# A change to a kernel

A Trainium2 kernel in raw Bass. Each change is traced through the code before it is run; then its result is given, and at the end why.

## The inputs

From the reference program:

~~~python
D_MODEL = 2048
BATCH = 1
SEQ = 256
DEPTH = 1
DEC_BATCH = 8
DEC_SEQ = 1
PAST_LEN = 256
PAGE_SIZE = 128
MIX_WIDTH = D_MODEL
ATT_WIDTH = MIX_WIDTH // 2
CONV_WIDTH = MIX_WIDTH - ATT_WIDTH
V_DIM = 128
N_ATT_HEADS = ATT_WIDTH // V_DIM
QK_HALF = V_DIM // 2
QK_DIM = 2 * QK_HALF
CONV_K = 3
N_GROUPS = 4
EXPERTS_PER_GROUP = 8
N_EXPERTS = N_GROUPS * EXPERTS_PER_GROUP
TOP_K = 2
D_EXPERT = D_MODEL // 4
MOE_BLOCK = 128
Q_BLOCK = 128
EPS = 1e-6
IN_COLS = 3 * ATT_WIDTH + 3 * CONV_WIDTH
kernel_name = "hybrid_diffattn_shortconv_hiermoe_step"
_drawn_inputs = setup_inputs
def setup_inputs(seed: int = 0) -> dict:
    key = jax.random.key(seed)
    ks = jax.random.split(key, 26)
    f32 = jnp.float32
    def nrm(k, shape, scale):
        return jax.random.normal(k, shape, f32) * scale
    n_pages = PAST_LEN // PAGE_SIZE
    n_used = DEC_BATCH * n_pages
    n_pool = n_used + max(1, n_used // 4)
    page_table = jax.random.permutation(ks[5], n_pool)[:n_used].reshape(DEC_BATCH, n_pages).astype(jnp.int32)
    return {
        "x_prompt": nrm(ks[0], (BATCH, SEQ, D_MODEL), 1.0),
        "x_sample": nrm(ks[1], (DEC_BATCH, DEC_SEQ, D_MODEL), 1.0),
        "cache_k": nrm(ks[2], (DEPTH, n_pool, PAGE_SIZE, N_ATT_HEADS, QK_DIM), 1.0),
        "cache_v": nrm(ks[3], (DEPTH, n_pool, PAGE_SIZE, N_ATT_HEADS, V_DIM), 1.0),
        "state_conv": nrm(ks[4], (DEPTH, DEC_BATCH, CONV_K - 1, CONV_WIDTH), 1.0),
        "page_table": page_table,
        "norm_mix": 1.0 + nrm(ks[6], (DEPTH, D_MODEL), 0.02),
        "w_in": nrm(ks[7], (DEPTH, D_MODEL, IN_COLS), D_MODEL ** -0.5),
        "g_q": 1.0 + nrm(ks[8], (DEPTH, QK_HALF), 0.02),
        "g_k": 1.0 + nrm(ks[9], (DEPTH, QK_HALF), 0.02),
        "lam_q1": nrm(ks[10], (DEPTH, QK_HALF), 0.1),
        "lam_k1": nrm(ks[11], (DEPTH, QK_HALF), 0.1),
        "lam_q2": nrm(ks[12], (DEPTH, QK_HALF), 0.1),
        "lam_k2": nrm(ks[13], (DEPTH, QK_HALF), 0.1),
        "g_sub": 1.0 + nrm(ks[14], (DEPTH, V_DIM), 0.02),
        "conv_w": nrm(ks[15], (DEPTH, CONV_K, CONV_WIDTH), CONV_K ** -0.5),
        "w_out": nrm(ks[16], (DEPTH, MIX_WIDTH, D_MODEL), MIX_WIDTH ** -0.5),
        "norm_ffn": 1.0 + nrm(ks[17], (DEPTH, D_MODEL), 0.02),
        "w_router_group": nrm(ks[18], (DEPTH, D_MODEL, N_GROUPS), D_MODEL ** -0.5),
        "b_router_group": nrm(ks[19], (DEPTH, N_GROUPS), 0.01),
        "w_router_expert": nrm(ks[20], (DEPTH, D_MODEL, N_EXPERTS), D_MODEL ** -0.5),
        "b_router_expert": nrm(ks[21], (DEPTH, N_EXPERTS), 0.01),
        "w_gate": nrm(ks[22], (DEPTH, N_EXPERTS, D_MODEL, D_EXPERT), D_MODEL ** -0.5),
        "w_up": nrm(ks[23], (DEPTH, N_EXPERTS, D_MODEL, D_EXPERT), D_MODEL ** -0.5),
        "w_down": nrm(ks[24], (DEPTH, N_EXPERTS, D_EXPERT, D_MODEL), D_EXPERT ** -0.5),
    }
def setup_inputs(seed=0):
    import zlib
    import numpy as np
    out = dict(_drawn_inputs(seed))
    spreads = {}
    factors = {'g_q': 3.228,
     'lam_q1': 5.193,
     'g_sub': 8.403,
     'b_router_group': 4.504,
     'b_router_expert': 26.83,
     'norm_ffn': 4.018}
    for name, (base, spread) in spreads.items():
        noise = np.random.default_rng([zlib.crc32(name.encode()), seed]).standard_normal(out[name].shape)
        drawn = base * np.exp(spread * noise) if base else spread * noise
        out[name] = __import__('jax').numpy.asarray(drawn.astype(out[name].dtype))
    for name, factor in factors.items():
        out[name] = (out[name] * factor).astype(out[name].dtype)
    return out
~~~

## The kernel

This version passes the check below. Parts that the changes do not touch are left out, as marked.

~~~python
from contextlib import ExitStack
import concourse.bass as bass
from concourse import mybir
F32 = mybir.dt.float32
I32 = mybir.dt.int32
ALU = mybir.AluOpType
ACT = mybir.ActivationFunctionType
AX = mybir.AxisListType
P = 128
D = 2048
KT = D // P
SEQ = 256
NB = 8
T = SEQ + NB
TT = 3
H = 8
HD = 128
HALF = HD // 2
# ... lines 19 to 36 left out
EG = 4
C = P // EG
NG = NE // EG
PASS_SLOTS = NE * C
MAXPASS = -(-T // C)
UPE = 6
UPG = UPE * EG
RG = 8
RE = RG + NE
FRONT = ([("q", u) for u in range(4)] + [("k", u) for u in range(4)] + [("v", u) for u in range(4)]
         + [("C", 0), ("X", 0), ("B", 0), ("QB", 0), ("KP", 0), ("KP", 1),
            ("C", 1), ("X", 1), ("B", 1), ("QB", 1), ("KP", 2),
            ("C", 2), ("X", 2), ("B", 2), ("KP", 3),
            ("C", 3), ("X", 3), ("B", 3)]
         + [("VP", u) for u in range(4)] + [("W", u) for u in range(8)])
NFRONT = len(FRONT)
COLUMN = {"q": 0, "k": ATT, "v": 2 * ATT, "B": 3 * ATT, "C": 3 * ATT + CONV, "X": 3 * ATT + 2 * CONV}
# ... lines 54 to 64 left out
CONSTS = [("ident", P), ("ones", P), ("eps", 1), ("slope", 1), ("neg_c1", 1), ("c0", 1), ("kth", MAXPASS), ("token", NB),
          ("fold", C), ("blk", P), ("sel", H * NB), ("dist", SEQ), ("kpos", PAST)]
# ... lines 67 to 78 left out
STEPS = [(t, j) for j in range(EG) for t in (0, 2, 1)]
# ... lines 80 to 86 left out
MIX_BANKS = {s: (4, 5, 6, 7) for s in STEPS}
MIX_BANKS.update({(2, j): (2,) for j in range(EG)})
MIX_BANKS[(1, EG - 1)] = (0, 1, 3, 4)
Y_ORDER = [(0, g) for g in range(4)] + [(1, g) for g in range(4)] + [(2, 0), (2, 1), None, (2, 2), (2, 3)]
Y_BANKS = (4, 1, 2, 0)
NY = 12
# ... lines 93 to 105 left out
def build(nc, ins, outs):
    ctx = ExitStack()
    with ctx:
# ... lines 109 to 113 left out
        xa = sb("xa", [P, TT, D])
        bc = sb("bc", [P, 2 * KT * T])
# ... lines 116 to 123 left out
        bank = [ctx.enter_context(nc.psum_tensor(f"bank{i}", [P, 512], F32)) for i in range(8)]
# ... lines 125 to 131 left out
        ident = const("ident")
        hT = bc[:, 0:KT * T].rearrange("p (k t) -> p k t", t=T)
        qkT = bc[:, KT * T:].rearrange("p (k t) -> p k t", t=T)
        vrow = xa[:, 0, :].rearrange("p (t c) -> p t c", t=2)
        qrows = xa[0:NB, 0, 0:ATT]
        tmp = xa[:, 1:3, :].rearrange("p a n -> p (a n)")
# ... lines 138 to 152 left out
        pvrows = xa[:, 0, 0:ATT]
# ... lines 154 to 177 left out
        gffn = gains[:, :]
# ... lines 179 to 187 left out
        xs16 = xa[:, 2, 0:P]
# ... lines 189 to 194 left out
        h2s = bc[0:NB, y0:y0 + D]
        sel = bc[:, y0 + 2048:y0 + 2432].rearrange("p (t s) -> p t s", t=TT)
# ... lines 197 to 205 left out
        xeT = [bc[:, 512 * i:512 * i + 512].rearrange("p (k s) -> p k s", k=KT) for i in range(2)]
        ye = bc[:, 1024:1536]
        xrow = bc[:, 1536:2048]
        hidden = bc[C:2 * C, 2048:2560]
        second = [late("tri"), late("pad")[:, 0:P], const("blk")]
        catf = cat[:, :, :].rearrange("p k t -> p (k t)")
        h2 = catf[:, 0:2 * D].rearrange("p (t d) -> p t d", t=2)
# ... lines 213 to 314 left out
        h2_ready = sem("h2_ready")
        xa_ready = sem("xa_ready")
# ... lines 317 to 328 left out
        sel_ready = sem("sel_ready")
        gate_ready = sem("gate_ready")
        gathered = sem("gathered")
        xrow_copied = sem("xrow_copied")
        xe_T = sem("xe_T")
        xe_ready = sem("xe_ready")
# ... lines 335 to 351 left out
        xs_moved = sem("xs_moved")
# ... lines 353 to 378 left out
        def _(sp):
# ... lines 380 to 382 left out
            for t in range(2):
                sp.dma_start(xa[:, t, :], xp[t]).then_inc(x_in[t], 16)
            for n, (kind, u) in enumerate(FRONT):
                s = slot_of(n)
                if n == 0:
                    w0 = w_in[:, :, COLUMN[kind]:COLUMN[kind] + UC]
                    to = ring[:, s, :].rearrange("p (k c) -> p k c", k=KT)
                    sp.dma_start(to[:, 0:KT // 2, :], w0[:, 0:KT // 2, :]).then_inc(w0_half, 16)
                    sp.dma_start(to[:, KT // 2:, :], w0[:, KT // 2:, :]).then_inc(slot_full[s], 16)
# ... lines 392 to 420 left out
            wg = ins["w_gate"].rearrange("l (g j) (p k) f -> (l g) p j (k f)", j=EG, k=KT)
            wu = ins["w_up"].rearrange("l (g j) (p k) f -> (l g) p j (k f)", j=EG, k=KT)
            wd = ins["w_down"].rearrange("l (g j) (p k) d -> (l g) p j (k d)", j=EG, k=FC)
            def stream_unit(g, j, i, s):
                half = i % 2
                src = (wg, wu, wd)[i // 2][bass.ds(g, 1), :, j, half * UNIT:(half + 1) * UNIT].rearrange("o p n -> p (o n)")
                sp.dma_start(ring[:, s, :], src).then_inc(slot_full[s], 16)
            def expert_used(m, it):
                j, i = divmod(m, UPE)
                if i in (0, 2):
                    sp.wait_ge(unit_used, it * (2 * EG) + (2 * j + i // 2 + 1))
                else:
                    sp.wait_ge({1: g_done, 3: u_done, 4: down_half, 5: down_done}[i], it * EG + (j + 1))
            def group(g, it):
                for j in range(EG):
                    for i in range(UPE):
                        m = j * UPE + i
                        s = slot_of(NFRONT + m)
                        expert_used(m - SLOTS, it)
# ... lines 440 to 460 left out
            last = EG - 1
            def added(step, n):
                sp.wait_ge(mix_added, every + (ADDS_BY[step] + n))
            for t in range(2):
                for n in range(4):
                    added((t, last), n - 3)
                    cols = slice(512 * n, 512 * n + 512)
                    sp.dma_start(y[t][:, cols], xa[:, t, cols]).then_inc(y_stored, 16)
# ... lines 469 to 473 left out
        def _(pe):
# ... lines 475 to 478 left out
            for t in range(2):
                pe.wait_ge(x_in[t], 16)
                for g in range(4):
                    if t == 1 and g == 3:
                        pe.wait_ge(xT_dve, 1)
                    for kk in range(4):
                        k = 4 * g + kk
                        m = pe.transpose(bank[(X0_BANKS, X1_BANKS)[t][g]][:, kk * P:(kk + 1) * P], xa[:, t, k * P:(k + 1) * P], ident)
# ... lines 487 to 489 left out
            pe.transpose(bank[7][:, 0:nr], rawrows[0:nr, 0:P], ident[0:nr, 0:nr])
            pe.transpose(bank[7][:, P:2 * P], rawrows[:, P:2 * P], ident)
            pe.wait_ge(x_in[2], 16)
            pe.transpose(bank[7][:, 2 * P:3 * P], xs16, ident).then_inc(raw_T, 1)
# ... lines 494 to 501 left out
            def bank_free(n):
# ... lines 503 to 506 left out
                s, value = {"q": (qk_ready, i + 1), "k": (qk_ready, H + i + 1), "v": (v_copied, i + 1),
                            "C": (c_copied, i + 1), "X": (u_ready, i + 1), "B": (conv_ready, i + 1),
# ... lines 509 to 543 left out
            def rows(t):
# ... lines 545 to 551 left out
                if t >= H:
                    for i in range(2):
                        pe.transpose(bank[4][:, i * P:i * P + P], src[:, i * P:i * P + P], ident)
                pe.transpose(bank[4][0:NB, 2 * P:3 * P], src[:, SEQ:T], ident).then_inc(rows_T, 1)
# ... lines 556 to 560 left out
            def head_scores(h):
# ... lines 562 to 564 left out
                for q0, q1, b0 in ((P, SEQ, 0), (0, P, SEQ)):
                    for c in range(2):
                        half = slice(c * HALF, (c + 1) * HALF)
                        m = pe.matmul(bank[5 + c][:, b0:b0 + q1], qkT[half, h, q0:q1], qkT[half, H + h, 0:q1],
                                      start=True, stop=True)
                m.then_inc(scores, 1)
            def head_turn(h):
# ... lines 572 to 574 left out
                pe.transpose(bank[7][:, 0:P], diff[:, 2 * P:3 * P], ident)
                pe.transpose(bank[7][:, P:2 * P], diff[:, 0:P], ident)
                pe.transpose(bank[7][:, 2 * P:3 * P], diff[:, P:2 * P], ident).then_inc(diff_T, 1)
# ... lines 578 to 583 left out
            def sample_rows():
                pe.wait_ge(page_sum, NPAGES)
                pe.wait_ge(biased, H)
                for g in range(NPG):
                    pe.transpose(bank[5][:, g * PAGE:(g + 1) * PAGE],
                                 keysc[:, g, :, :, :].rearrange("p c h b -> p (c h b)"), ident)
                pe.wait_ge(self_ready, 1)
                pe.matmul(bank[6][:, 0:1], selfqk, const("ones")[:, 0:1], start=True, stop=True).then_inc(s_T, 1)
            def sample_keys():
                pe.wait_ge(s_probs, 1)
                for g in range(NPG):
                    pe.matmul(bank[6][:, g * H * NB:(g + 1) * H * NB], rowsc[:, g * PAGE:(g + 1) * PAGE], const("sel"),
                              start=True, stop=True)
                pe.matmul(bank[6][:, 2 * H * NB:3 * H * NB], const("ones"), selfsel, start=True, stop=True).then_inc(s_pair, 1)
            def sample_pv():
                pe.wait_ge(s_pair_copied, 2)
                pe.wait_ge(rows_out, 3 * H)
                for r in range(2):
                    for u in (2 * r, 2 * r + 1):
                        arrived(pe, ("VP", u))
                    for g in range(NPG):
                        for half in range(2):
                            for x in range(4):
                                b = 4 * r + x
                                page = ((b % 2) * NPG + g) * ATT + half * 512
                                m = pe.matmul(bank[4 + half][C * x:C * (x + 1), :], pairw[:, g, b, :],
                                              ring[:, front_at[("VP", b // 2)][0], page:page + 512],
                                              start=r == 0 and g == 0, stop=r == 1 and g == NPG - 1, skip_group_check=True)
                    m.then_inc(s_pv, 2)
            def sample_pick():
                pe.wait_ge(s_pv_copied, 2)
                pe.wait_ge(o_rooted, H)
                pick = ident.rearrange("p (j r h) -> p h r j", j=4, h=H)
# ... lines 617 to 645 left out
            pe.transpose(bank[5][0:(2 + NB) * CT, 0:P], stash, ident).then_inc(stash_T, 1)
            def router_products(j):
# ... lines 648 to 651 left out
                to = (bank[6][0:RE, 0:T], bank[7][64:64 + RE, 0:T])[j % 2]
                pe.matmul(to, wrv[:, j, :], yT[:, j, :], start=j < 2, stop=j >= KT - 2, skip_group_check=True
                          ).then_inc(router, 1)
            turned = [0]
            def y_turn(at):
                t, g = at
                n = P if t < 2 else NB
                to = bank[Y_BANKS[turned[0] % 4]]
                if turned[0] == 0:
                    pe.wait_ge(o_rooted, H + 1)
                if turned[0] >= 4:
                    pe.wait_ge(h2_ready, turned[0] - 3)
                for k in range(4):
                    m = pe.transpose(to[0:n, k * P:(k + 1) * P], yT[:, 4 * g + k, t * P:t * P + n], ident)
# ... lines 666 to 672 left out
            def keep_busy(n):
                for _ in range(n):
                    pe.matmul(bank[7][:, 0:P], ident, ident, start=True, stop=True)
            router_products(KT - 2)
            router_products(KT - 1)
            pe.wait_ge(sq_added, KT - 1)
            for t in range(TT):
                n = P if t < 2 else NB
                m = pe.matmul(bank[3][0:n, P + t:P + t + 1], sacc[:, t * P:t * P + n], const("ones")[:, 0:1], start=True, stop=True)
            m.then_inc(sums2, 1)
            pe.wait_ge(logits_copied, 1)
            pe.wait_ge(stash_out, 1)
            for t in range(TT):
                n = P if t < 2 else NB
                m = pe.transpose(bank[5][0:n, t * RE:(t + 1) * RE], logitsT[:, t * P:t * P + n], ident[64:64 + RE, 64:64 + RE])
            m.then_inc(logits_T, 1)
            for at in Y_ORDER:
                if at is not None:
                    y_turn(at)
                    continue
                pe.wait_ge(assigned, 1)
                pe.wait_ge(late_in, 16)
                pe.matmul(bank[3][:, 0:4 * NE], late("tri"), both4, start=True, stop=False,
                          skip_group_check=True)
                pe.wait_ge(assigned, 2)
# ... lines 698 to 715 stand in the diff
                            lhs, rhs = sel[:, t, j * C:(j + 1) * C], h2[:, t, cols]
                        else:
                            lhs, rhs = sel[0:NB, t, j * C:(j + 1) * C], h2s[:, cols]
                        m = pe.matmul(bank[4][c * C:(c + 1) * C, :], lhs, rhs, start=t == 0, stop=t == TT - 1, skip_group_check=True)
# ... lines 720 to 734 stand in the diff
                with pe.Fori(0, NG) as g:
                    it = r * NG + g
                    def weights(j, i):
                        m = j * UPE + i
                        s = slot_of(NFRONT + m)
                        before = sum(slot_of(NFRONT + x) == s for x in range(m + 1))
                        pe.wait_ge(slot_full[s], it * (16 * UPG // SLOTS) + (front_total[s] + 16 * before))
                        return ring[:, s, :]
                    def unit_products(j, b, i):
                        w = weights(j, 2 * b + i).rearrange("p (k f) -> p k f", f=F)
                        for x in range(8):
                            k, c = 8 * i + x, x % 4
                            m = pe.matmul(bank[b][c * C:(c + 1) * C, :], xeT[j % 2][:, (k % 4) * 4 + k // 4, :], w[:, x, :],
                                          start=i == 0 and x < 4, stop=i == 1 and x >= 4, skip_group_check=True)
                        m.then_inc((unit_used, (g_done, u_done)[b])[i], 1)
                    def fold(e):
                        pe.wait_ge(g_copied, e + 1)
                        pe.wait_ge(u_copied, e + 1)
                        pe.matmul(bank[3][0:C, :], const("fold"), g_sb, start=True, stop=True, skip_group_check=True)
                        pe.matmul(bank[3][C:2 * C, :], const("fold"), u_sb, start=True, stop=True, skip_group_check=True
                                  ).then_inc(folded, 1)
                    def turn_hidden(e):
                        for c in range(FC):
                            m = pe.transpose(bank[3][:, c * C:(c + 1) * C], hidden[:, c::FC], ident[C:2 * C, C:2 * C])
                        m.then_inc(hidden_T, 1)
                    def down(j, i):
                        w = weights(j, 4 + i).rearrange("p (c d) -> p c d", c=FC // 2)
                        for c in range(FC // 2):
                            for n in range(4):
                                m = pe.matmul(bank[2][n * C:(n + 1) * C, :], actT[:, i * FC // 2 + c, :], w[:, c, n * 512:(n + 1) * 512],
                                              start=i == 0 and c == 0, stop=i == 1 and c == FC // 2 - 1, skip_group_check=True)
                        m.then_inc((down_half, down_done)[i], 1)
                    def adds_done(step, n=0):
                        pe.wait_ge(mix_added, it * NADDS + (NADDS + ADDS_BY[step] + n))
                    def mix(step):
                        t, j = step
                        to = MIX_BANKS[step]
                        for n in range(4):
                            rows_ = slice(n * C, (n + 1) * C)
                            if t == 2:
                                m = pe.matmul(bank[to[0]][rows_, :], gateT[rows_, 2, 0:C], ye[rows_, :],
                                              start=True, stop=True, skip_group_check=True)
                                continue
                            if step == (1, EG - 1) and n == 3:
                                adds_done((0, j), -3)
                            m = pe.matmul(bank[to[n]][:, :], gateT[rows_, t, :], ye[rows_, :], start=True, stop=True)
                        m.then_inc(mixed, 1)
                    def turn_gate(j):
                        for t in range(TT):
                            for c in range(4):
                                m = pe.matmul(bank[5][c * C:(c + 1) * C, t * P:(t + 1) * P], gate[:, t, j * C:(j + 1) * C], ident,
                                              start=True, stop=True, skip_group_check=True)
# ... lines 787 to 796 stand in the diff
                                adds_done((1, j - 2))
                            mix((0, j - 1))
                            mix((2, j - 1))
                        unit_products(j, 0, 1)
                        if j >= 1:
                            adds_done((0, j - 1))
                            mix((1, j - 1))
                        else:
                            pe.wait_ge(mix_added, it * NADDS + NADDS)
                        unit_products(j, 1, 0)
                        if j >= 1:
                            adds_done((1, j - 1))
                            turn_gate(j)
                        gather((j + 1) % EG, it)
                        unit_products(j, 1, 1)
                        fold(e)
                        if j == 0:
                            pe.wait_ge(gate_ready, it + 1)
                            turn_gate(j)
                        pe.wait_ge(gateT_copied, e + 1)
                        turn_rows(e + 2, (0, 1, 2))
                        pe.wait_ge(hidden_ready, e + 1)
                        turn_rows(e + 2, (3,))
                        turn_hidden(e)
                        pe.wait_ge(act_ready, e + 1)
                        if j >= 1:
                            adds_done((2, j - 1))
# ... lines 824 to 830 stand in the diff
        def _(act):
            A = nc.scalar.activation
            act.dma_start(consts[:, 0:NFIRST], ins["consts"][:, 0:NFIRST]).then_inc(consts_in, 16)
            act.wait_ge(zeroed, 1)
            A(nmax[:, 1:2], nmax[:, 0:1], ACT.Sqrt)
            act.dma_start(xs16, ins["x_sample"].rearrange("b o (k c) -> (b o k) c", c=P)).then_inc(x_in[2], 16)
            for part, src in ((rawrows[3 * CT + KT:3 * CT + 2 * KT, 0:P], ins["norm_mix"].rearrange("l (k p) -> (l k) p", p=P)),
                              (rawrows[3 * CT:3 * CT + KT, 0:P], ins["norm_ffn"].rearrange("l (k p) -> (l k) p", p=P)),
                              (rawrows[0:3 * CT, 0:P], ins["conv_w"].rearrange("l j (i p) -> (l j i) p", p=P)),
                              (rawrows[:, P:2 * P], ins["state_conv"].rearrange("l b j (i p) -> (l b j i) p", p=P))):
                act.dma_start(part, src).then_inc(raw_in, 16)
            act.wait_ge(x_in[0], 16)
            A(sqjunk, xa[:, 0, :], ACT.Square, accum_out=ssum[:, 0:1]).then_inc(sums1, 1)
            act.wait_ge(consts_in, 16)
            act.wait_ge(sums1, 1)
            A(srstd[:, 0:1], ssum[:, 0:1], ACT.Sqrt, bias=const("eps"), scale=1.0 / D).then_inc(sqrt1, 1)
            act.wait_ge(x_in[1], 16)
            A(sqjunk4, xa[:, 1, D // 2:], ACT.Square, accum_out=ssum[:, 3:4]).then_inc(sums1, 1)
            act.wait_ge(x_in[2], 16)
            A(sqjunk2, xs16, ACT.Square, accum_out=ssum[:, 2:3]).then_inc(sums1, 1)
            def copy_x1(g):
                act.wait_ge(h_T, 5 + g)
                A(cat[:, 4 * g:4 * g + 4, P:SEQ], bank[X1_BANKS[g]].rearrange("p (k c) -> p k c", k=4), ACT.Copy
                  ).then_inc(xT_copied, 1)
# ... lines 855 to 858 left out
            A(rawT, bank[7][:, 0:3 * CT + 2 * KT], ACT.Copy)
            A(cat[:, :, SEQ:T], bank[7][:, 2 * P:3 * P].rearrange("p (b k) -> p k b", k=KT), ACT.Copy).then_inc(raw_copied, 1)
# ... lines 861 to 865 left out
            A(prevT, bank[7][:, P:2 * P], ACT.Copy).then_inc(raw_copied, 1)
# ... lines 867 to 876 left out
            vec(gffn, ins["norm_ffn"].rearrange("l (p k) -> (l p) k", k=KT))
# ... lines 878 to 895 left out
            def copy_v(h):
# ... lines 897 to 900 left out
                A(vT[t % 2], bank[t % 3][:, 0:T], ACT.Copy)
                A(vTs[:, h * NB:(h + 1) * NB], bank[t % 3][:, SEQ:T], ACT.Copy).then_inc(v_copied, 1)
            def rows_outgoing(t):
                stage, s = kvstage[t % 2], stored[t % 2]
                cols = slice((t % H) * HD, (t % H + 1) * HD)
                act.wait_ge(rows_T, t + 1)
                if t < H:
                    A(qrows[:, cols], bank[4][0:NB, 2 * P:3 * P], ACT.Copy).then_inc(rows_out, 1)
# ... lines 909 to 918 left out
                if t >= 2 * H:
                    A(vrow[:, :, cols], bank[4][:, 0:2 * P].rearrange("p (t c) -> p t c", t=2), ACT.Copy).then_inc(v_rows, 1)
                else:
                    A(stage[:, 0:2 * P], bank[4][:, 0:2 * P], ACT.Copy)
                A(stage[0:NB, 2 * P:3 * P], bank[4][0:NB, 2 * P:3 * P], ACT.Copy).then_inc(rows_out, 1)
                act.wait_ge(rows_out, t + 1)
                name = "k" if t < 2 * H else "v"
                src = stage[:, 0:2 * P].rearrange("p (t c) -> p t c", t=2) if t < 2 * H else vrow[:, :, cols]
                if t >= 2 * H:
                    act.wait_ge(v_rows, t - 2 * H + 1)
                act.dma_start(outs[name + "_prompt"].rearrange("l o (t p) h d -> p (l o t) (h d)", p=P)[:, :, cols],
                              src).then_inc(s, 16)
                act.dma_start(outs[name + "_sample"].rearrange("l b o h d -> (l b o) (h d)")[:, cols],
                              stage[0:NB, 2 * P:3 * P]).then_inc(s, 16)
                n_stored[t % 2] += 32
            def head_root(h, cols=SEQ):
# ... lines 935 to 937 left out
                A(ord_[:, 0:cols], bank[3 if h < H else 4][:, 0:cols], ACT.Sqrt, bias=const("eps"), scale=1.0 / HD).then_inc(o_rooted, 1)
            for n in range(NIN):
# ... lines 940 to 943 left out
                elif (n - BCX) % 3 == 0:
# ... lines 945 to 948 left out
                    A(ctmp, bank[n % 3][:, 0:T], ACT.Copy).then_inc(c_copied, 1)
# ... lines 950 to 961 left out
                if stage == 1 and 0 <= h < H:
                    act.wait_ge(diff_T, h + 1)
                    A(diffT, bank[7][:, 0:3 * P], ACT.Copy).then_inc(diffT_copied, 1)
# ... lines 965 to 976 left out
            act.wait_ge(tile_done, NIN)
            act.wait_ge(xT_stored, 16)
            for part, ks in enumerate((slice(0, 2), slice(2, KT))):
                act.dma_start(yT[:, ks, :], xT_dram[:, ks, :]).then_inc(xT_in[part], 16)
            act.wait_ge(stash_T, 1)
            A(outrows[0:(2 + NB) * CT, :], bank[5][0:(2 + NB) * CT, 0:P], ACT.Copy).then_inc(stash_out, 1)
            act.wait_ge(stash_out, 1)
            act.dma_start(outs["conv_prompt"].rearrange("l o r (i p) -> (l o r i) p", p=P), outrows[0:2 * CT, :]
                          ).then_inc(stored[0], 16)
            for b in range(NB):
                act.dma_start(outs["conv_sample"].rearrange("l b r (i p) -> (l b) r i p", p=P)[b, 1],
                              outrows[(2 + b) * CT:(3 + b) * CT, :]).then_inc(stored[1], 16)
            for j in range(KT):
                act.wait_ge(y_copied, j + 1)
                if j >= 3:
                    act.wait_ge(sq_added, j - 2)
                A(sqy[j % 2] if j else sacc, yT[:, j, :], ACT.Square).then_inc(y_squared, 1)
            act.wait_ge(sums2, 1)
            A(rms[:, 0:2], bank[3][:, P:P + 2], ACT.Sqrt, bias=const("eps"), scale=1.0 / D).then_inc(rms_ready, 1)
            A(rms[0:NB, 2:3], bank[3][0:NB, P + 2:P + 3], ACT.Sqrt, bias=const("eps")[0:NB, :], scale=1.0 / D).then_inc(rms_ready, 1)
            n_turned = 0
            for at in Y_ORDER:
                if at is None:
                    continue
                t, g = at
                act.wait_ge(y_T, n_turned + 1)
                n = P if t < 2 else NB
# ... lines 1004 to 1015 stand in the diff
            A(gex, gex, ACT.Exp).then_inc(gexed, 1)
            A(ew, ew, ACT.Exp).then_inc(gexed, 1)
            act.wait_ge(x2_zero, 1)
            for n in range(4):
                A(xa[n * C:n * C + NB, 2, 0:512].rearrange("p (q k) -> p q k", k=KT),
                  h2s.rearrange("p (k q) -> p q k", k=KT)[:, 32 * n:32 * n + 32, :], ACT.Copy).then_inc(xs_moved, 1)
            act.wait_ge(routed, 1)
            npass = act.value_load(npass_sb[0:1, 0:1], min_val=1, max_val=MAXPASS)
            with act.Fori(0, npass) as r:
                with act.Fori(0, NG) as g:
                    it = r * NG + g
                    for j in range(EG):
                        e = it * EG + j
                        act.wait_ge(g_done, e + 1)
                        A(g_sb, bank[0][:, :], ACT.Copy).then_inc(g_copied, 1)
                        def copy_gate():
                            act.wait_ge(gate_T, e + 1)
                            act.wait_ge(mixed, it * NSTEPS + (NSTEPS + (STEP_AT[(1, j - 1)] + 1 if j else 0)))
                            A(gateT, bank[5][:, 0:TT * P].rearrange("p (t s) -> p t s", t=TT), ACT.Copy).then_inc(gateT_copied, 1)
                        if j >= 1:
                            copy_gate()
                        copy_rows(e + 2)
                        act.wait_ge(folded, e + 1)
                        A(hidden, bank[3][0:C, :], ACT.Silu).then_inc(silu_done, 1)
                        if j == 0:
                            copy_gate()
                        act.wait_ge(down_done, e + 1)
                        A(ye, bank[2][:, :], ACT.Copy).then_inc(ye_copied, 1)
            act.wait_ge(mix_added, npass * (NG * NADDS) + ADDS_BY[(2, EG - 1)])
            for n in range(4):
                act.dma_start(outs["y_sample"].rearrange("b o d -> b (o d)")[:, n * 512:(n + 1) * 512],
                              xa[n * C:n * C + NB, 2, 0:512]).then_inc(y_stored, 16)
        @block.vector
        def _(dve):
# ... lines 1050 to 1057 left out
            V.tensor_tensor_reduce(sqjunk3, xa[:, 1, 0:D // 2], xa[:, 1, 0:D // 2], 1.0, 0.0, ALU.mult, ALU.add, ssum[:, 1:2]
# ... lines 1059 to 1061 left out
            V.tensor_scalar(spread[:, 0, :], ident, srstd[:, 0:1], None, ALU.mult).then_inc(spread_ready, 1)
# ... lines 1063 to 1070 left out
            V.tensor_scalar(spread[:, 1, :], ident, srstd[:, 1:2], None, ALU.mult).then_inc(spread_ready, 1)
# ... lines 1072 to 1161 left out
            def self_scores():
                st.do(V.memset(selfqk, 0.0))
                for c in range(2):
                    q = slice(c * HALF, (c + 1) * HALF)
# ... lines 1166 to 1171 left out
            def sample_max():
# ... lines 1173 to 1180 left out
                V.tensor_scalar(selfsel, const("sel"), rowsc[:, PAST:PAST + 1], None, ALU.mult).then_inc(s_probs, 1)
# ... lines 1182 to 1189 left out
            def sample_copy():
# ... lines 1191 to 1193 left out
                for half in range(2):
                    V.tensor_copy(pvrows[:, half * 512:(half + 1) * 512], bank[4 + half][:, :]).then_inc(s_pv_copied, 1)
# ... lines 1196 to 1260 left out
            def rows_of(x, n):
                return x.unsqueeze(1).to_broadcast([P, TT, n])
# ... lines 1263 to 1282 left out
            st.do(V.tensor_tensor(mask, rows_of(late("group"), NE), gidx[:, :, 0:1].to_broadcast([P, TT, NE]), ALU.not_equal))
# ... lines 1284 to 1287 left out
            st.add(V.tensor_tensor(oh1, iota_e, eidx[:, :, 0:1].to_broadcast([P, TT, NE]), ALU.is_equal))
# ... lines 1289 to 1301 left out
            V.tensor_tensor(before_[:, 2, :], before_[:, 1, :], both[:, 2, :], ALU.add).then_inc(assigned, 1)
            st.add(V.tensor_tensor(oh2, iota_e, eidx[:, :, 1:2].to_broadcast([P, TT, NE]), ALU.is_equal))
            st.add(V.tensor_scalar(ebase.rearrange("p (a t) -> p t a", a=2), eat[:, :, 0:2], float(C), None, ALU.mult))
            st.add(V.reciprocal(srstd[:, 0:TT], rms[:, 0:TT]))
            st.add(V.tensor_tensor(ew, etop[:, :, 1:2], etop[:, :, 0:1], ALU.subtract))
            st.do(V.tensor_tensor(gex, lg, gtop[:, :, 0:1].to_broadcast([P, TT, GROUPS]), ALU.subtract))
            st.add(V.tensor_tensor(ew, ew, srstd[:, 0:TT].unsqueeze(2), ALU.mult))
            V.tensor_tensor(gex, gex, srstd[:, 0:TT].unsqueeze(2).to_broadcast([P, TT, GROUPS]), ALU.mult).then_inc(gex_ready, 1)
            dve.wait_ge(ranked, 1)
            rank = bank[3][:, 0:TT * NE].rearrange("p (t e) -> p t e", t=TT)
            st.add(V.tensor_tensor(ranked_of[:, 0], oh1, rank, ALU.mult))
            st.do(V.tensor_tensor(ranked_of[:, 1], oh2, rank, ALU.mult))
            st.do(V.tensor_reduce(rank_f, ranked_of.rearrange("p a t e -> p (a t) e"), AX.X, ALU.add))
            st.do(V.tensor_copy(rank_i, rank_f))
            st.add(V.tensor_scalar(within, rank_i, C - 1, None, ALU.bitwise_and))
            st.do(V.scalar_tensor_tensor(ebase, rank_f, float(NE), ebase, ALU.mult, ALU.add))
            st.do(V.scalar_tensor_tensor(pos, within, -float(NE - 1), ebase, ALU.mult, ALU.add))
            def select(a, b, each):
                for t in range(TT):
                    st.add(V.tensor_scalar(second[t][:, a:b], iota[:, a:b], pos2[:, t:t + 1], None, ALU.is_equal))
                    st.do(V.tensor_scalar(sel[:, t, a:b], iota[:, a:b], pos1[:, t:t + 1], srstd[:, t:t + 1], ALU.is_equal, ALU.mult))
                    ins_ = V.scalar_tensor_tensor(sel[:, t, a:b], second[t][:, a:b], srstd[:, t:t + 1], sel[:, t, a:b],
                                                  ALU.mult, ALU.add)
                    if each or t == TT - 1:
                        ins_.then_inc(sel_ready, 1)
# ... lines 1327 to 1336 stand in the diff
            st.do(V.tensor_reduce(cmax, bank[3][:, TT * NE:(TT + 1) * NE], AX.X, ALU.max))
            st.do(V.tensor_scalar(cwork, const("kth"), cmax, None, ALU.is_lt))
            st.do(V.tensor_reduce(cpass, cwork, AX.X, ALU.add))
# ... lines 1340 to 1346 stand in the diff
            st.do(V.tensor_tensor(w_n, w_n, gs, ALU.mult))
            st.do(V.reciprocal(w1.unsqueeze(2), w_n))
            st.do(V.tensor_tensor(w2.unsqueeze(2), w1.unsqueeze(2), ew, ALU.mult))
            dve.wait_ge(routed, 1)
            npass = dve.value_load(npass_sb[0:1, 0:1], min_val=1, max_val=MAXPASS)
            before = st.n
            with dve.Fori(0, npass) as r:
                with dve.Fori(0, NG) as g:
                    it = r * NG + g
                    st.base = it * LOOP_STEPS
                    for t in range(TT):
                        st.add(V.tensor_scalar(gate[:, t, :], iota, pos1[:, t:t + 1], w1[:, t:t + 1], ALU.is_equal, ALU.mult))
                    st.wait()
                    for t in range(TT):
                        ins_ = V.scalar_tensor_tensor(gate[:, t, :], second[t], w2[:, t:t + 1], gate[:, t, :], ALU.mult, ALU.add)
                        if t < TT - 1:
                            st.add(ins_)
                        else:
                            ins_.then_inc(gate_ready, 1)
                    st.wait()
                    dve.wait_ge(gate_ready, it + 1)
                    st.do(V.tensor_scalar(pos, pos, -float(P), None, ALU.add))
                    def mix_adds(step):
                        t, j = step
                        to = MIX_BANKS[step]
                        dve.wait_ge(mixed, it * NSTEPS + (NSTEPS + STEP_AT[step] + 1))
                        if t == 2:
                            V.tensor_tensor(xa[:, 2, 0:512], xa[:, 2, 0:512], bank[to[0]][:, :], ALU.add).then_inc(mix_added, 1)
                            return
                        for n in range(4):
                            cols = slice(n * 512, (n + 1) * 512)
                            V.tensor_tensor(xa[:, t, cols], xa[:, t, cols], bank[to[n]][:, :], ALU.add).then_inc(mix_added, 1)
                    for j in range(EG):
                        e = it * EG + j
                        if j == 1:
                            dve.wait_ge(xa_ready, 8)
                            dve.wait_ge(xs_moved, 4)
# ... lines 1384 to 1389 left out
                        V.tensor_tensor(hidden, hidden, bank[3][C:2 * C, :], ALU.mult).then_inc(hidden_ready, 1)
                        dve.wait_ge(hidden_T, e + 1)
                        V.tensor_copy(actT, bank[3][:, 0:P].rearrange("p (c s) -> p c s", c=FC)).then_inc(act_ready, 1)
                        gain(e + 2, j + 1)
                        if j == EG - 2:
                            select(0, P, False)
                    for t in (0, 2, 1):
                        mix_adds((t, EG - 1))
            assert st.n - before == LOOP_STEPS, st.n - before
        @block.gpsimd
        def _(pool):
            G = nc.gpsimd
            G.memset(nmax[:, 0:1], 0.0).then_inc(zeroed, 1)
            G.memset(cold, 0.0).then_inc(cold_zero, 1)
            pool.dma_start(outs["conv_sample"][0, :, 0, :], ins["state_conv"][0, :, 1, :]).then_inc(state_stored, 16)
            pool.wait_ge(h_ready, 1)
            def multiply_page(j):
# ... lines 1407 to 1413 left out
                kp = ring[:, s, (j % PPU) * ATT:(j % PPU + 1) * ATT]
                G.tensor_tensor(kp, kp, ring[:, sq_, (b % 4) * ATT:(b % 4 + 1) * ATT], ALU.mult).then_inc(page_mul, 1)
            for i in range(CT):
                if PAGES_AT[i]:
                    pool.wait_ge(diffed, min(i + (BCX - HEAD0) // 3, H - 1) + 1)
                    for j in range(PAGES_BY[i], PAGES_BY[i + 1]):
                        multiply_page(j)
                    pool.wait_ge(page_mul, PAGES_BY[i + 1])
            pool.wait_ge(scores, H)
            pool.wait_ge(self_ready, 1)
            G.memset(wrv, 0.0).then_inc(wr_zero, 1)
            G.memset(rbias, FAR).then_inc(wr_zero, 1)
            pool.wait_ge(wr_zero, 2)
            pool.dma_start(wrv[:, :, 0:GROUPS], ins["w_router_group"].rearrange("l (k p) e -> (l p) k e", p=P)).then_inc(wr_in, 16)
            pool.dma_start(wrv[:, :, RG:], ins["w_router_expert"].rearrange("l (k p) e -> (l p) k e", p=P)).then_inc(wr_in, 16)
            pool.dma_start(rbias[:, 0:GROUPS], ins["b_router_group"].partition_broadcast(P).rearrange("p l e -> p (l e)")
                           ).then_inc(wr_in, 16)
            pool.dma_start(rbias[:, RG:], ins["b_router_expert"].partition_broadcast(P).rearrange("p l e -> p (l e)")
                           ).then_inc(wr_in, 16)
            pool.wait_ge(wr_in, 64)
            G.tensor_tensor(wrv, wrv, gffnT.unsqueeze(2).to_broadcast([P, KT, RE]), ALU.mult).then_inc(wr_ready, 1)
            pool.wait_ge(o_ready, H + 1)
            G.memset(xa[:, 2, 0:512], 0.0).then_inc(x2_zero, 1)
            pool.dma_start(consts[:, late0:late0 + 512], ins["late"]).then_inc(late_in, 16)
            pool.wait_ge(xe_ready, 1)
            for t in range(2):
                for g in range(4):
                    G.tensor_copy(xa[:, t, 512 * g:512 * g + 512].rearrange("p (q k) -> p q k", k=KT),
                                  h2[:, t, :].rearrange("p (k q) -> p q k", k=KT)[:, 32 * g:32 * g + 32, :]).then_inc(xa_ready, 1)
    return nc
VECS = 10
STORED = (32 * H, 32 * H)
LOOP_STEPS = (2 * TT - 1) + 1 + (3 * TT - 1)
def _constants():
    import numpy as np
    c = np.zeros((P, NCONST), np.float32)
    def put(name, x):
        a, b = CONST_AT[name]
        c[:, a:b] = x
    r = np.arange(P)
    put("ident", np.eye(P))
    put("ones", 1.0)
    put("fold", np.tile(np.eye(C), (EG, 1)))
    put("blk", np.kron(np.eye(2), np.ones((HALF, HALF))) / HALF)
    put("sel", np.tile(np.eye(H * NB), (2, 1)))
    back = P + r[:, None] - np.arange(SEQ)[None, :]
    put("dist", np.where(back >= 0, -back, FAR))
    put("kpos", np.arange(PAST)[None, :] - PAST)
    put("slope", np.tile(np.repeat(SLOPES, NB), 2)[:, None])
    put("neg_c1", -(r >= HALF)[:, None].astype(np.float32))
    put("c0", (r < HALF)[:, None])
    put("token", np.kron(np.eye(NB), np.ones((KT, 1))))
    put("kth", C * np.arange(MAXPASS)[None, :])
    put("eps", EPS)
    late = np.zeros((P, 512), np.float32)
    def put_late(name, x):
# ... lines 1470 to 1490 left out
~~~

## The check

Each version is built for the chip and then run in the instruction-level simulator with its race detector on. The run must end, and the outputs must be finite and agree with the reference within bounds. A version can fail by a data race, a semaphore race, a deadlock, NaN or inf, wrong values, a read of memory that it has not written, or a refusal by the build. The simulator fills memory that was never written with NaN and refuses most reads of bytes that still belong to an earlier tile.

## Change 1, to the kernel above

~~~diff
--- before.py
+++ after.py
@@ -698,18 +698,12 @@
                 pe.matmul(bank[3][:, NE:(TT + 1) * NE], const("ones"), before_.rearrange("p t e -> p (t e)"), start=False, stop=True,
                           skip_group_check=True).then_inc(ranked, 1)
             def gather(j, it):
-                if j == 0 and it is not None:
+                if j == 0:
                     pe.wait_ge(sel_ready, it + 5)
                 elif j == 1:
                     pe.wait_ge(sel_ready, it + 4)
                     pe.wait_ge(mix_added, it * NADDS + NADDS)
                 for t in range(TT):
-                    if it is None:
-                        pe.wait_ge(sel_ready, t + 1)
-                        if t == 0:
-                            pe.wait_ge(h2_ready, 9)
-                        if t == 2:
-                            pe.wait_ge(h2_ready, NY)
                     for c in range(4):
                         cols = slice(c * 512, (c + 1) * 512)
                         if t < 2:
@@ -720,15 +714,35 @@
                 m.then_inc(gathered, 1)
             def turn_rows(e, parts=range(4)):
                 if parts[0] == 0:
-                    pe.wait_ge(xrow_copied, e)
+                    pe.wait_ge(xrow_copied, e + 1)
                 for m_ in parts:
                     m = pe.transpose(bank[5][:, m_ * P:(m_ + 1) * P], xrow[:, m_ * P:(m_ + 1) * P], ident)
                 if parts[-1] == 3:
                     m.then_inc(xe_T, 1)
-            gather(0, None)
-            keep_busy(2)
-            turn_rows(1)
-            keep_busy(2)
+            def first_rows(half):
+                for t in range(TT):
+                    if half == 0:
+                        pe.wait_ge(sel_ready, t + 1)
+                        if t == 0:
+                            pe.wait_ge(h2_ready, 9)
+                        if t == 2:
+                            pe.wait_ge(h2_ready, NY)
+                    for c in range(4):
+                        cols = slice(c * 512 + half * 256, c * 512 + half * 256 + 256)
+                        if t < 2:
+                            lhs, rhs = sel[:, t, 0:C], h2[:, t, cols]
+                        else:
+                            lhs, rhs = sel[0:NB, t, 0:C], h2s[:, cols]
+                        m = pe.matmul(bank[(4, 6)[half]][c * C:(c + 1) * C, 0:256], lhs, rhs, start=t == 0, stop=t == TT - 1,
+                                      skip_group_check=True)
+                m.then_inc(gathered, 1)
+            first_rows(0)
+            first_rows(1)
+            for half in range(2):
+                pe.wait_ge(xrow_copied, half + 1)
+                for m_ in (2 * half, 2 * half + 1):
+                    m = pe.transpose(bank[(5, 7)[half]][:, m_ * P:(m_ + 1) * P], xrow[:, m_ * P:(m_ + 1) * P], ident)
+                m.then_inc(xe_T, 1)
             pe.wait_ge(routed, 1)
             npass = pe.value_load(npass_sb[0:1, 0:1], min_val=1, max_val=MAXPASS)
             with pe.Fori(0, npass) as r:
@@ -787,10 +801,11 @@
                         m.then_inc(gate_T, 1)
                     for j in range(EG):
                         e = it * EG + j
-                        pe.wait_ge(xe_ready, e + 1)
+                        pe.wait_ge(xe_ready, 2 * e + 1)
                         if j == 0:
                             pe.wait_ge(mix_added, it * NADDS + (NADDS - 3))
                         unit_products(j, 0, 0)
+                        pe.wait_ge(xe_ready, 2 * e + 2)
                         if j >= 1:
                             pe.wait_ge(ye_copied, e)
                             if j >= 2:
@@ -824,7 +839,7 @@
                         down(j, 0)
                         down(j, 1)
                     pe.wait_ge(ye_copied, it * EG + EG)
-                    pe.wait_ge(xe_ready, it * EG + (EG + 1))
+                    pe.wait_ge(xe_ready, it * (2 * EG) + (2 * EG + 2))
                     for t in (0, 2, 1):
                         mix((t, EG - 1))
         @block.scalar
@@ -1004,12 +1019,13 @@
                 to = (h2[:, t, :] if t < 2 else h2s).rearrange("p (k q) -> p k q", k=KT)[:, :, 32 * g:32 * g + 32]
                 A(to, bank[Y_BANKS[n_turned % 4]][0:n, :].rearrange("p (q k) -> p k q", k=KT), ACT.Copy).then_inc(h2_ready, 1)
                 n_turned += 1
-            def copy_rows(e, first=False):
-                act.wait_ge(gathered, e)
-                if not first:
-                    act.wait_ge(xe_T, e - 1)
+            def copy_rows(e):
+                act.wait_ge(gathered, e + 1)
+                act.wait_ge(xe_T, e)
                 A(xrow, bank[4][:, :], ACT.Copy).then_inc(xrow_copied, 1)
-            copy_rows(1, True)
+            for half in range(2):
+                act.wait_ge(gathered, half + 1)
+                A(xrow[:, half * 256:half * 256 + 256], bank[(4, 6)[half]][:, 0:256], ACT.Copy).then_inc(xrow_copied, 1)
             act.wait_ge(stored[0], STORED[0] + 16)
             act.wait_ge(stored[1], STORED[1] + 16 * NB)
             act.wait_ge(gex_ready, 1)
@@ -1327,10 +1343,17 @@
                     else:
                         st.add(ins_)
             def gain(e, j):
-                dve.wait_ge(xe_T, e)
+                dve.wait_ge(xe_T, e + 1)
                 V.tensor_tensor(xeT[j % 2].rearrange("p (m c) s -> p m c s", m=4),
                                 bank[5][:, :].rearrange("p (m c s) -> p m c s", m=4, c=4),
                                 gffn.rearrange("p (c m) -> p m c", c=4).unsqueeze(3).to_broadcast([P, 4, 4, C]), ALU.mult
+                                ).then_inc(xe_ready, 2)
+            def first_gain(half):
+                dve.wait_ge(xe_T, half + 1)
+                part = slice(2 * half, 2 * half + 2)
+                V.tensor_tensor(xeT[0].rearrange("p (m c) s -> p m c s", m=4)[:, part],
+                                bank[(5, 7)[half]][:, :].rearrange("p (m c s) -> p m c s", m=4, c=4)[:, part],
+                                gffn.rearrange("p (c m) -> p m c", c=4).unsqueeze(3).to_broadcast([P, 4, 4, C])[:, part], ALU.mult
                                 ).then_inc(xe_ready, 1)
             select(0, C, True)
             select(C, P, False)
@@ -1340,7 +1363,8 @@
             V.memset(esum[:, 0:1], 0.0).then_inc(mix_added, NADDS)
             V.memset(esum[:, 1:2], 0.0).then_inc(mixed, NSTEPS)
             V.tensor_copy(npass_sb[0:1, 0:1], cpass[0:1, :]).then_inc(routed, 1)
-            gain(1, 0)
+            first_gain(0)
+            first_gain(1)
             dve.wait_ge(gexed, 2)
             st.add(V.tensor_reduce(gs, gex, AX.X, ALU.add))
             st.do(V.tensor_scalar(w_n, ew, 1.0, None, ALU.add))
~~~

### Trace

1. The diff, hunk by hunk.
- Hunk 1: `gather` loses its `it is None` branch, with the waits on `sel_ready` and `h2_ready`.
- Hunk 2: `turn_rows` waits `xrow_copied` at `e + 1`. `gather(0, None)`, `turn_rows(1)` and two `keep_busy(2)` give way to `first_rows(0)`, `first_rows(1)` (banks 4 and 6, columns 0:256) and two pairs of transposes (banks 5 and 7). `gathered` and `xe_T` rise twice.
- Hunk 3: the group loop waits `xe_ready` at `2 * e + 1` before `unit_products(j, 0, 0)` and at `2 * e + 2` after it.
- Hunk 4: the tail wait becomes `it * (2 * EG) + (2 * EG + 2)`.
- Hunk 5: `copy_rows(e)` shifts its waits by one; two half copies fill `xrow`.
- Hunk 6: `gain` waits `xe_T` at `e + 1` and adds 2 to `xe_ready`; `first_gain(half)` writes part of `xeT[0]` and adds 1.
- Hunk 7: `gain(1, 0)` becomes `first_gain(0)`, `first_gain(1)`.

2. Counts of the four semaphores. The prologue brings `gathered`, `xrow_copied`, `xe_T` and `xe_ready` each to 2. At e = 0, `gather(1, 0)` makes `gathered` 3; `copy_rows(2)` waits `gathered` 3 and `xe_T` 2, making `xrow_copied` 3; `turn_rows(2, ...)` waits 3, making `xe_T` 3; `gain(2, 1)` waits 3, making `xe_ready` 4. At e = 1 the waits are 3 and 4, both met by that single increment. At e = 2 they are 5 and 6, with `xe_ready` 6 after `gain(3, 2)`. At e = 3, `gain(5, 4)` makes 10; the tail with it = 0 waits 8 + 2 = 10. For it = 1, e = 4 waits 9 and 10. The counts agree, with no deadlock in them.

3. Waits of the removed branch. `first_rows(0)` keeps `sel_ready` t + 1, `h2_ready` 9 at t = 0 and `h2_ready` NY at t = 2. `first_rows(1)` has none, but follows on the same queue, whose waits have already been passed. Every operand of half 1 (`sel[:, t, 0:C]`, `h2`, `h2s`) is therefore ready. The remaining `gather` is called only with a numeric `it`, so dropping `it is not None` changes nothing.

4. Bank 4 in `first_rows(0)`. `Y_BANKS` is (4, 1, 2, 0), so bank 4 takes turns 0, 4 and 8; `h2_ready` 9 says turn 8 was copied out. Closed.

5. Bank 6 in `first_rows(1)`. Its earlier users are the even `router_products`. Their reader stands in lines left out; PE has passed `logits_copied` 1, then `logits_T`, and `sel_ready` comes from routing made from those logits. Nothing printed contradicts it. Bank 7 in the second transposes held odd router products and follows the same chain; `keep_busy` wrote it only from PE.

6. Banks 5 and 7 against VectorE. Transposes of m_ = 0, 1 go to `bank[5][:, 0:256]`, those of m_ = 2, 3 to `bank[7][:, 256:512]`. `first_gain` slices its view of the bank at m = 0, 1 or m = 2, 3, so columns 0:256 and 256:512. Columns match. PE writes bank 7 while VectorE may read bank 5: separate banks. The logits transposes once in bank 5 were consumed before `sel_ready`.

7. `xrow` contents. Half 0 takes `h2` columns c*512 to c*512 + 255 to rows c*C and `xrow[:, 0:256]`; half 1 takes c*512 + 256 onward to `xrow[:, 256:512]`. That equals the former layout. ScalarE writes the second half of `xrow` while PE reads the first: disjoint bytes.

8. Accumulation. `start=t == 0` for c = 0..3 lands on partitions 0-31, 32-63, 64-95 and 96-127, one quadrant each. The Trainium skill's PSUM page states that the clearing covers a bank times the written quadrants, so the four groups of a bank do not disturb one another.

9. Pool's `pool.wait_ge(xe_ready, 1)`. It now passes after `first_gain(0)`. Pool then reads `h2` and writes `xa[:, 0:2]`. PE has by then finished both `first_rows`: matmuls complete in program order per the Trainium skill's TensorE page, and the half 0 transposes that raised `xe_T` come after both. Later half 1 work touches `xrow`, `xeT` and PSUM, not `xa`. Closed.

10. Which part of `xeT[0]` does `xe_ready` 1 cover? `first_gain(0)` writes `xeT[0].rearrange("p (m c) s -> p m c s", m=4)[:, 0:2]`: m = 0, 1 with c = 0..3, which is second-axis indices 0..7. `first_gain(1)` writes indices 8..15.

11. What does `unit_products(0, 0, 0)` read? The index is `(k % 4) * 4 + k // 4` with k = 8*i + x. For i = 0, k = 0..7 gives 0, 4, 8, 12, 1, 5, 9, 13. The split of `first_gain` is by m = k % 4, while the split of the units is by c = k // 4. So indices 8, 12, 9 and 13 (k = 2, 3, 6, 7) belong to `first_gain(1)`, yet are read after only `pe.wait_ge(xe_ready, 2 * e + 1)` = 1.

12. Does another wait order `first_gain(1)` before these reads? PE's waits between its own half 1 transposes and the unit are `routed` 1, raised by `V.tensor_copy(npass_sb...)` before either `first_gain`; `mix_added` NADDS - 3, raised by a memset earlier still; and `slot_full` inside `weights`, raised by weight DMAs. PE's half 1 transposes precede `first_gain(1)`, not follow it. The wait at 2, `pe.wait_ge(xe_ready, 2 * e + 2)`, comes after the eight matmuls. Nothing orders VectorE's write of indices 8..15 before the reads of 8, 9, 12 and 13.

13. The later trips: `gain` adds 2 at once after writing all sixteen indices, so at e >= 1 the wait at `2 * e + 1` covers everything. The fault is confined to e = 0. There the matmuls may meet older contents of `bc[:, 256:512]`, bytes under `hT` earlier.

14. Remaining legality: `first_gain` has one PSUM tensor input and one from SBUF; output and bank views are [P, 2, 4, C]. The ScalarE copies read PSUM and write SBUF. No build objection appears.

15. Weighing. The counts, banks and layout hold. The deciding fault is the unordered pair in SBUF: the first unit's reads of `xeT[0]` indices 8, 9, 12 and 13 against `first_gain(1)`'s write. The missing order does not depend on timing, so the race detector should report it before any wrong sum reaches an output. The forecast is a data race at the first expert's first unit.

Verdict before the run: it fails with a data race (chance of passing: 4 in 100).

### Result

The version failed with a data race.

~~~text
RaceCondition: Single-core race (core 0)
READ(bc) without proper synchronization with prior op WRITE(bc) which is DVE instruction #395, but this READ is only synchronized with DVE instructions through #394.
Prior Instruction I-4591 : DVE TensorTensor wait:S[xe_T]>=2 out=[dt.float32@bc_set+256:[[8448, 128], [1, 256]]] in=[dt.float32@bank7_set+256:[[512, 128], [1, 256]], dt.float32@gains_set+2:[[16, 128], [1, 2], [4, 4], [0, 32]]] op=AluOpType.mult  update:S[xe_ready]++1
Current Instruction I-2685 :  PE Matmult out=[dt.float32@bank0_set+32768:[[512, 32], [1, 512]]] in=[dt.float32@ring_set+9216:[[32768, 128], [1, 512]], dt.float32@bc_set+256:[[8448, 128], [1, 32]]] start_tensor_calc=True stop_tensor_calc=False tile_size=(128, 32) tile_position=(0, 64) 
~~~

## Trying a fix

Steps 11 and 12 found it. I-4591 is `first_gain(1)`, writing from `bc_set+256`, index 8; I-2685, at tile_position (0, 64), is x = 2 reading index 8. A repair can wait for count 2 before x = 2, 3, 6, 7, leaving 0, 1, 4, 5 ahead.

~~~diff
--- before.py
+++ after.py
@@ -757,5 +757,7 @@
                     def unit_products(j, b, i):
                         w = weights(j, 2 * b + i).rearrange("p (k f) -> p k f", f=F)
-                        for x in range(8):
+                        for x in (0, 1, 4, 5, 2, 3, 6, 7):
+                            if b == 0 and i == 0 and x == 2:
+                                pe.wait_ge(xe_ready, it * (2 * EG) + (2 * j + 2))
                             k, c = 8 * i + x, x % 4
                             m = pe.matmul(bank[b][c * C:(c + 1) * C, :], xeT[j % 2][:, (k % 4) * 4 + k // 4, :], w[:, x, :],
@@ -806,5 +808,4 @@
                             pe.wait_ge(mix_added, it * NADDS + (NADDS - 3))
                         unit_products(j, 0, 0)
-                        pe.wait_ge(xe_ready, 2 * e + 2)
                         if j >= 1:
                             pe.wait_ge(ye_copied, e)
~~~

The four products before the wait read indices 0, 4, 1, 5, all from `first_gain(0)`; the other four follow both halves. Each c keeps its x < 4 product first, so `start` and `stop` hold per quadrant, and x = 7 stays last for the increment. The remaining risk is a hidden race in left-out users of banks 6 and 7 or of `xa`; it weighs little. Chance of passing: 90 in 100.

The patched version passed the check.

The pass confirms that index 8 was read too early and that ordering all four late indices suffices; it was not run on a chip. The patch cures the fault: x = 0, 1, 4, 5 still need `first_gain(0)` alone. Only x = 2, 3, 6, 7 wait for `first_gain(1)`, whose indices they read. The new x order reaches every call of `unit_products`. The printed code shows no second place to mend.

## Why change 1 failed

The rule, from the Trainium skill's architecture page, is that engines run in parallel and only semaphores order them: a wait for a count covers only the accesses that were finished before the increment that reaches it. Before the change one `gain(1, 0)` wrote all sixteen indices before `xe_ready` reached 1, so the first unit's permuted reads were covered. On a chip PE could multiply stale bytes, so harm is possible there (not run).

The trace in hindsight. Steps 10 to 12 decided it. The result confirms index 8, the first of the four named (8, 9, 12, 13) that the unit reaches; the other three are likely races too, as the run stopped at the first.

Step 5's list of bank 6's earlier users is incomplete: besides the even `router_products`, `head_scores`, `sample_rows` and `sample_keys`, among others, also write that bank. Step 5 admits a reader in left-out lines; step 6's "were consumed before `sel_ready`" also rests on left-out lines. The pass of the patched version supports both in the simulator, since the patch leaves `first_rows`, the half transposes, their banks and the waits in front of them alone.

To carry over. When one producer is split into halves with separate semaphore counts, list the indices that each half writes and those that the first consumer reads before its second wait; a permuted index such as `(k % 4) * 4 + k // 4` can cross the split.
